# A change to a kernel

A Trainium2 kernel in raw Bass. Each change is traced through the code before it is run; then its result is given, and at the end why.

## The inputs

From the reference program:

~~~python
D_MODEL = 1024
BATCH = 1
SEQ = 512
DEPTH = 2
N_MIXERS = 2
ROPE_THETA = 500000.0
RMS_EPS = 1e-6
Q_BLOCK = 128
MLA_HEADS = 16
MLA_NOPE = 128
MLA_ROPE = 64
MLA_V = 128
MLA_QK = MLA_NOPE + MLA_ROPE
MLA_Q_LORA = 384
MLA_KV_LORA = 256
MLA_IN = MLA_Q_LORA + MLA_KV_LORA + MLA_ROPE + MLA_HEADS * MLA_V
NSA_HEADS = 16
NSA_GROUPS = 4
NSA_HPG = NSA_HEADS // NSA_GROUPS
NSA_DK = 96
NSA_DV = 64
NSA_ROT = NSA_DK // 4
CMP_LEN = 32
CMP_STRIDE = 16
SEL_LEN = 64
N_SELECT = 16
WINDOW = 512
NSA_Q_BLOCK = 64
SEL_FORCE = 1e4
NSA_SIZES = (NSA_HEADS * NSA_DK,
             NSA_GROUPS * NSA_DK, NSA_GROUPS * NSA_DV,
             NSA_GROUPS * NSA_DK, NSA_GROUPS * NSA_DV,
             NSA_GROUPS * NSA_DK, NSA_GROUPS * NSA_DV,
             3 * NSA_HEADS, NSA_HEADS * NSA_DV)
NSA_IN = sum(NSA_SIZES)
kernel_name = "hybrid_mla_nsa_gated_trunk"
_drawn_inputs = setup_inputs
def setup_inputs(seed: int = 0) -> dict:
    key = jax.random.key(seed)
    k = jax.random.split(key, 24)
    n_mla = (DEPTH + N_MIXERS - 1) // N_MIXERS
    n_nsa = (DEPTH + N_MIXERS - 2) // N_MIXERS
    def dense(kk, shape):
        return jax.random.normal(kk, shape, jnp.float32) * shape[-2] ** -0.5
    def gain(kk, shape):
        return 1.0 + 0.05 * jax.random.normal(kk, shape, jnp.float32)
    x = jax.random.normal(k[0], (BATCH, SEQ, D_MODEL), jnp.float32)
    offsets = jax.random.randint(k[1], (BATCH, 1), 0, 1024, dtype=jnp.int32)
    positions = offsets + jnp.arange(SEQ, dtype=jnp.int32)[None, :]
    return {
        "x": x,
        "positions": positions,
        "norm_g": gain(k[2], (DEPTH, D_MODEL)),
        "mla_w_in": dense(k[3], (n_mla, D_MODEL, MLA_IN)),
        "mla_g_cq": gain(k[4], (n_mla, MLA_Q_LORA)),
        "mla_w_uq": dense(k[5], (n_mla, MLA_Q_LORA, MLA_HEADS * MLA_QK)),
        "mla_g_ckv": gain(k[6], (n_mla, MLA_KV_LORA)),
        "mla_w_ukv": dense(k[7], (n_mla, MLA_KV_LORA, MLA_HEADS * (MLA_NOPE + MLA_V))),
        "mla_g_q": gain(k[8], (n_mla, MLA_QK)),
        "mla_g_k": gain(k[9], (n_mla, MLA_QK)),
        "mla_w_out": dense(k[10], (n_mla, MLA_HEADS * MLA_V, D_MODEL)),
        "nsa_w_in": dense(k[11], (n_nsa, D_MODEL, NSA_IN)),
        "nsa_g_q": gain(k[12], (n_nsa, NSA_DK)),
        "nsa_g_k": gain(k[13], (n_nsa, 3, NSA_DK)),
        "nsa_pe_k": 0.02 * jax.random.normal(k[14], (n_nsa, CMP_LEN, NSA_DK), jnp.float32),
        "nsa_w1_k": dense(k[15], (n_nsa, CMP_LEN * NSA_DK, NSA_DK)),
        "nsa_w2_k": dense(k[16], (n_nsa, NSA_DK, NSA_DK)),
        "nsa_pe_v": 0.02 * jax.random.normal(k[17], (n_nsa, CMP_LEN, NSA_DV), jnp.float32),
        "nsa_w1_v": dense(k[18], (n_nsa, CMP_LEN * NSA_DV, NSA_DV)),
        "nsa_w2_v": dense(k[19], (n_nsa, NSA_DV, NSA_DV)),
        "nsa_w_out": dense(k[20], (n_nsa, NSA_HEADS * NSA_DV, D_MODEL)),
    }
def setup_inputs(seed=0):
    import zlib
    import numpy as np
    out = dict(_drawn_inputs(seed))
    spreads = {}
    factors = {'norm_g': 3.798,
     'mla_g_cq': 8.0,
     'mla_g_ckv': 7.961,
     'mla_g_q': 8.0,
     'mla_g_k': 8.0,
     'nsa_g_q': 8.0,
     'nsa_g_k': 8.0,
     'nsa_pe_k': 8.0,
     'nsa_pe_v': 64.0}
    for name, (base, spread) in spreads.items():
        noise = np.random.default_rng([zlib.crc32(name.encode()), seed]).standard_normal(out[name].shape)
        drawn = base * np.exp(spread * noise) if base else spread * noise
        out[name] = __import__('jax').numpy.asarray(drawn.astype(out[name].dtype))
    for name, factor in factors.items():
        out[name] = (out[name] * factor).astype(out[name].dtype)
    return out
~~~

## The kernel

This version passes the check below. Parts that the changes do not touch are left out, as marked.

~~~python
from contextlib import ExitStack
import numpy as np
import concourse.bass as bass
from concourse import mybir
F32 = mybir.dt.float32
F32R = mybir.dt.float32r
BF16 = mybir.dt.bfloat16
I32 = mybir.dt.int32
ACT = mybir.ActivationFunctionType
ALU = mybir.AluOpType
AX = mybir.AxisListType
P = 128
SEQ, DM = 512, 1024
NT = SEQ // P
EPS = 1e-6
# ... lines 16 to 21 stand in the diff
CQ, CKV = 384, 256
KQ, KKV = CQ // P, CKV // P
CC = CQ + CKV + ROPE
ZZ = H * DV0
HALF0 = ROPE // 2
# ... lines 27 to 29 left out
G, HPG, DK, DV = 4, 4, 96, 64
ROT = DK // 4
HALF1 = ROT // 2
LCMP, STRIDE = 32, 16
NCMP = (SEQ - LCMP) // STRIDE + 1
NC = 32
# ... lines 36 to 45 left out
KP = 4
CW = 512
# ... lines 48 to 52 left out
class Order:
    def __init__(self, eng, sem):
        self.eng, self.sem, self.n, self.base = eng, sem, 0, 0
    def link(self, ins):
        ins.then_inc(self.sem, 1)
        self.n += 1
        self.eng.wait_ge(self.sem, self.base + self.n)
    def enter(self, i, steps):
        self.start, self.steps = self.base + self.n, steps
        self.base, self.n = self.start + i * steps, 0
    def leave(self, trips):
        assert self.n == self.steps, (self.n, self.steps)
        self.base, self.n = self.start + trips * self.steps, 0
# ... lines 66 to 69 left out
def trunk(nc, x, positions, inv_freq, norm_g, mla_w_in, mla_g_cq, mla_w_uq, mla_g_ckv, mla_w_ukv,
          mla_g_q, mla_g_k, mla_w_out, nsa_w_in, nsa_g_q, nsa_g_k, nsa_pe_k, nsa_w1_k, nsa_w2_k,
          nsa_pe_v, nsa_w1_v, nsa_w2_v, nsa_w_out, out):
    with ExitStack() as whole:
        names = set()
        def sem(name):
            assert name not in names
            names.add(name)
            return whole.enter_context(nc.semaphore(name))
        def sb(ctx, name, shape, dt=F32):
            return ctx.enter_context(nc.sbuf_tensor(name, shape, dt))
        keep = lambda name, shape, dt=F32: sb(whole, name, shape, dt)
        whole.enter_context(nc.allow_non_contiguous_dma(reason="gains and positions are short"))
        bank = [whole.enter_context(nc.psum_tensor(f"bank{b}", [P, 512], F32)) for b in range(8)]
# ... lines 84 to 92 stand in the diff
        gq0 = keep("gq0", [P, QK])
        gk0 = keep("gk0", [P, QK])
        gq1 = keep("gq1", [P, DK])
        gk1 = keep("gk1", [P, 3, DK])
        w_raw = [keep(f"w_raw{s}", [P, KP, CW]) for s in range(2)]
        w_hi = [keep(f"w_hi{s}", [P, KP, CW], F32R) for s in range(2)]
        w_lo = [keep(f"w_lo{s}", [P, KP, CW], F32R) for s in range(2)]
# ... lines 100 to 109 left out
        def hi_piece(act, g, slot, round_, width):
# ... lines 111 to 113 left out
            nc.scalar.activation(w_hi[slot][:, :, 0:width], w_raw[slot][:, :, 0:width],
                                 ACT.Copy).then_inc(w_hi_made, 1)
# ... lines 116 to 119 left out
        def first_pieces(w, col0, width):
            rows = w.rearrange("(k p) c -> p k c", p=P)
            return [rows[:, j * KP:(j + 1) * KP, col0:col0 + width] for j in range(2)]
        def stream(ctx, loops, act_hi, act_lo, evacuate, loaded, split, ahead, behind):
# ... lines 124 to 142 left out
            def load(sp):
                def one(entry, c, j):
                    w, col0, width, chunks, what, ppc, p0, a0 = entry
                    rows = w.rearrange("(k p) c -> p k c", p=P)
# ... lines 147 to 168 left out
            def products(pe):
                for w, col0, width, chunks, what, ppc, p0, a0 in plan:
                    def chunk(c):
                        for j in range(ppc):
                            pe.wait_ge(w_lo_made, p0 + c * ppc + j + 1)
                            for t in range(NT):
# ... lines 175 to 177 left out
                                for k in range(KP):
                                    kt = j * KP + k
                                    tok = slice(t * P, (t + 1) * P)
# ... lines 181 to 201 left out
        def transpose_block(ctx, tag, src, kt, gain, dst_hi, dst_lo, norm=None, piece=None):
# ... lines 203 to 211 left out
            def _(act):
                o = Order(act, act_o)
                for t in range(NT if norm else 0):
                    for s, (c0, width) in enumerate(norm):
                        o.link(nc.scalar.activation(junk[:, 0:width], src[:, t, c0:c0 + width], ACT.Square,
                                                    scale=float(width) ** -0.5, accum_out=ms[:, t, s:s + 1]))
                if piece:
                    hi_piece(act, piece_base[0], 0, piece_base[0] // 2, piece)
                for k in range(kt):
                    act.wait_ge(turned, k + 1)
                    nc.scalar.activation(dst_hi[:, k, :], bank[k % 8][:, :], ACT.Copy,
                                         scale=gain[:, k:k + 1] if gain is not None else 1.0
# ... lines 224 to 280 left out
            def _(dve):
                evacuation(dve)
        g_cols = keep("g_cols", [P, 32])
        g_x = [g_cols[:, 0:8], g_cols[:, 8:16]]
# ... lines 285 to 291 stand in the diff
        kvr = at_slab("kvr", 32, [P, NT, KVR + GW])
        gates = kvr[:, :, KVR:KVR + GW]
        kT_hi = at_slab("kT_hi", 104, [DK + 2, 2, G, SEQ], F32R)
        kT_lo = at_slab("kT_lo", 120, [DK, 2, G, SEQ], F32R)
        v_diag = at_slab("v_diag", 53, [P, G, NT, DV])
        kcT = at_slab("kcT", 57, [DK, 2, G, NC], F32R)
        with ExitStack() as layer:
            z_sb = at_slab("z_sb", 0, [P, NT, ZZ])
            with ExitStack() as ctx:
                place = lambda name, off, shape, dt=F32: nc.alloc_sbuf_tensor_at(name, shape, dt, offset=slab_at + 32 * KB + off)
# ... lines 302 to 307 left out
                negmax = place("negmax", 21 * KB + 128, [P, 2, NT])
# ... lines 309 to 316 left out
                c_sb = place("c_sb", 54 * KB, [P, NT, CC])
                junk_x = place("junk_x", 65 * KB, [P, DM])
                junk_c = place("junk_c", 69 * KB, [P, CQ])
                rot_pe = place("rot_pe", 71 * KB, [P, 4, NT, HALF0])
                pos_i = place("pos_i", 75 * KB, [P, NT + 1], I32)
                pos_f = place("pos_f", 75 * KB + 32, [P, NT + 1])
                freq = place("freq", 75 * KB + 64, [P, FREQS])
                ang = place("ang", 76 * KB, [P, (NT + 1) * FREQS])
                turns = place("turns", 77 * KB, [P, (NT + 1) * FREQS])
                red = place("red", 78 * KB, [P, (NT + 1) * FREQS])
# ... lines 327 to 332 stand in the diff
                rot = place("rotq", 92 * KB, [P, 4, 2, HALF0])
                sq_junk = place("sq_junk", 93 * KB, [P, 2 * QK + NOPE])
                prob = place("prob", 95 * KB, [P, 2, SEQ])
                probT = place("probT", 99 * KB, [P, 2, SEQ])
# ... lines 337 to 351 left out
                score_bank, pt_bank, o_bank = [bank[0], bank[1]], bank[2], bank[3]
                x_bank = [bank[6], bank[7]]
# ... lines 354 to 361 left out
                s_done, max_done, exp_done = sem("s_done"), sem("max_done"), sem("exp_done")
# ... lines 363 to 432 left out
                def _(sp):
# ... lines 434 to 465 left out
                    for g in range(G):
                        sp.dma_start(pos_i[g * NC:g * NC + NCMP, NT:NT + 1],
                                      positions[0, LCMP - 1:SEQ].rearrange("(n s) -> n s", n=1).rearrange("n s -> s n")
                                      [0:SEQ - LCMP + 1:STRIDE, :]).then_inc(pos_loaded, 16)
                    sp.dma_start(freq[:, :], row(inv_freq).to_broadcast([P, FREQS])).then_inc(pos_loaded, 16)
                    sp.dma_start(gq0[:, :], row(mla_g_q[0]).to_broadcast([P, QK])).then_inc(gains_loaded, 16)
                    sp.dma_start(gk0[:, :], row(mla_g_k[0]).to_broadcast([P, QK])).then_inc(gains_loaded, 16)
                    sp.dma_start(gq1[:, :], row(nsa_g_q[0]).to_broadcast([P, DK])).then_inc(gains_loaded, 16)
                    for b in range(3):
                        sp.dma_start(gk1[:, b, :], row(nsa_g_k[0, b]).to_broadcast([P, DK])).then_inc(gains_loaded, 16)
# ... lines 476 to 502 left out
                    for g in range(1, NM):
                        mid_piece(g)
                        if g == OUT_PIECES + 2:
                            sp.wait_ge(m_done, NT * OUT_PIECES)
                            for dst, src in ((pek[:, :], nsa_pe_k[0]), (pev[:, :], nsa_pe_v[0]),
                                             (w2k[:, :], nsa_w2_k[0]), (w2v[:, :], nsa_w2_v[0])):
                                sp.dma_start(dst, src).then_inc(small_in, 16)
                            sp.dma_start(w1k[:, :, :], nsa_w1_k[0].rearrange("(l d) e -> d l e", d=DK)).then_inc(w1k_in, 16)
                            sp.dma_start(w1v[:, :, :], nsa_w1_v[0].rearrange("(l d) e -> d l e", d=DV)).then_inc(w1v_in, 16)
                        if g == OUT_PIECES + 14:
                            sp.wait_ge(cmp_out, 1)
                            sp.wait_ge(cleared, 2)
                            for i in range(NT):
                                sp.dma_start(v_diag[i * NC:(i + 1) * NC, :, i, :], vcmp[:, :, :]).then_inc(spread, 16)
# ... lines 517 to 524 left out
                def _(pe):
# ... lines 526 to 537 left out
                    def product(n, t, kt):
                        width = chunks[n][1]
                        tok, k, s = slice(t * P, (t + 1) * P), kt % KP, kt // KP
# ... lines 541 to 585 left out
                    def project_q(m):
# ... lines 587 to 597 left out
                        tok = slice(t * P, (t + 1) * P)
# ... lines 599 to 602 left out
                    def project_kv(m):
# ... lines 604 to 614 left out
                        tok = slice(t * P, (t + 1) * P)
# ... lines 616 to 619 left out
                    def turn(m):
# ... lines 621 to 627 left out
                        dst = x_bank[m % 2]
# ... lines 629 to 634 left out
                    def scores(s):
# ... lines 636 to 639 left out
                        if s > 1:
                            pe.wait_ge(exp_done, s - 1)
                        tok, keys = slice(i * P, (i + 1) * P), slice(0, (i + 1) * P)
                        hi, lo = qkT_hi[a], qkT_lo[a]
                        dst = score_bank[i % 2][:, keys]
# ... lines 645 to 651 stand in the diff
                        pe.wait_ge(exp_done, s + 1)
                        if s:
                            pe.wait_ge(pt_ready, s)
                        for j in range(i + 1):
# ... lines 656 to 683 left out
                    def turn_o(k):
                        if k == 0:
                            pe.wait_ge(q_scaled, H // 2 * NT)
# ... lines 687 to 703 left out
                    def mid_product(g, t, k, high, low):
                        w, k0, c0, width = mid[g]
                        kt, tok = k0 + k, slice(t * P, (t + 1) * P)
# ... lines 707 to 709 left out
                    def out_products():
                        for g in range(OUT_J):
                            pe.wait_ge(m_lo, g + 1)
                            for k in range(KP):
                                kt = g * KP + k
                                pe.wait_ge(o_lo_made, kt + 1)
                                for t in range(NT):
                                    if kt == 0 and t == NT - 1:
                                        pe.wait_ge(o_free, 4 * H + 1)
# ... lines 719 to 829 left out
                def _(act):
# ... lines 831 to 847 left out
                    def silu_z(n, t):
                        act.wait_ge(a_done, NT * n + t + 1)
                        c0, width = chunks[n][0] - CC, chunks[n][1]
                        nc.scalar.activation(z_sb[:, t, c0:c0 + width], bank[t][:, 0:width], ACT.Silu,
                                             scale=ms_x[:, t:t + 1]).then_inc(z_left, 1)
# ... lines 853 to 911 left out
                    def q_stats(m):
# ... lines 913 to 915 left out
                        for c in range(2):
                            last = nc.scalar.activation(sq_junk[:, c * QK:(c + 1) * QK], q_of(m)[:, c * QK:(c + 1) * QK], ACT.Square,
                                                        scale=float(QK) ** -0.5, accum_out=ms_q[:, m % NT, c:c + 1])
                        last.then_inc(q_squares, 1)
                    def kv_stats(m):
# ... lines 921 to 925 left out
                        nc.scalar.activation(sq_junk[:, 2 * QK:], kv_of(m)[:, 0:NOPE], ACT.Square,
                                             scale=float(QK) ** -0.5, accum_out=ms_k[:, m % NT:m % NT + 1]).then_inc(k_squares, 1)
# ... lines 928 to 934 left out
                    def exponential(s):
                        act.wait_ge(max_done, s + 1)
                        a, i = s // NT % 2, s % NT
                        keys = (i + 1) * P
# ... lines 939 to 941 left out
                    def probs_out(s):
                        act.wait_ge(t_done, s + 1)
                        i = s % NT
                        nc.scalar.activation(probT[:, i % 2, 0:(i + 1) * P], pt_bank[:, 0:(i + 1) * P],
                                             ACT.Copy).then_inc(pt_ready, 1)
# ... lines 947 to 965 left out
                    def mid_high(g):
                        act.wait_ge(m_landed[g % 2], 16 * (g // 2 + 1))
                        if g < 2:
                            act.wait_ge(kv_done, NT * (H - 1 + g))
                            act.wait_ge(q_done, NT * (H // 2 - 1 + g))
# ... lines 971 to 973 left out
                        nc.scalar.activation(w_hi[g % 2][:, :, 0:width], w_raw[g % 2][:, :, 0:width],
                                             ACT.Copy).then_inc(m_hi, 1)
                    def o_high(k):
                        act.wait_ge(o_turned, k + 1)
                        nc.scalar.activation(o_hi[:, k, :], bank[4 + k % 4][:, :], ACT.Copy).then_inc(o_hi_made, 1)
                    def x1_high(k):
                        act.wait_ge(x1_turned, k + 1)
                        nc.scalar.activation(h1_hi[:, k, :], bank[4 + k % 4][:, :], ACT.Copy,
                                             scale=g_x[1][:, k:k + 1]).then_inc(h1_hi_made, 1)
# ... lines 983 to 1023 left out
                    def k_high(u):
                        act.wait_ge(kt_turned, u + 1)
                        nc.scalar.activation(kT_hi[0:DK, u // G, u % G, :], bank[4 + u % G][0:DK, :], ACT.Copy).then_inc(kt_hi, 1)
                    def middle():
# ... lines 1028 to 1058 left out
                        for s in range(2 * NIN):
# ... lines 1060 to 1062 left out
                            if s == 2 * NIN - 1:
                                act.wait_ge(w_landed[0], 16)
                                act.wait_ge(m_done, NT * (NM - 1))
                                nc.scalar.activation(w_hi[0][:, :, :], w_raw[0][:, :, :], ACT.Copy).then_inc(w_hi_made, 1)
# ... lines 1067 to 1076 left out
                    def tanh():
                        act.wait_ge(n_left, 4 * NT)
                        nc.scalar.activation(gates, gates, ACT.Tanh, scale=0.5).then_inc(gate_act, 1)
                    def kc_high():
                        act.wait_ge(kt_turned, 2 * G + 1)
                        nc.scalar.activation(kcT[:, 0, :, :], bank[4][0:DK, 0:P].rearrange("p (g n) -> p g n", g=G),
                                             ACT.Copy).then_inc(kt_hi, 1)
# ... lines 1084 to 1090 left out
                def _(pool):
# ... lines 1092 to 1094 left out
                    nc.gpsimd.memset(minus_half[:, :], -0.5)
                    oa.link(nc.gpsimd.memset(zeros[:, :], 0.0))
                    z = zeros[:, 0:P]
                    nc.gpsimd.affine_select(out=ident[:, :], in_=z, compare_op=ALU.not_equal, fill=1.0,
# ... lines 1099 to 1105 stand in the diff
                                            pattern=[[P, NT], [-STRIDE, NC]], channel_multiplier=1
                                            ).then_inc(made, 1)
                    def lo(g):
                        pool.wait_ge(a_hi, g + 1)
# ... lines 1110 to 1114 left out
                    oa.link(nc.gpsimd.tensor_scalar(ms_x[:, :], ms_x[:, :], EPS, None, ALU.add))
# ... lines 1116 to 1127 left out
                    def q_factor(m):
                        pool.wait_ge(q_squares, m + 1)
                        at = ms_q[:, m % NT, :]
                        o.link(nc.gpsimd.tensor_tensor(at, at, kpe_ms[:, m % NT, 0:1].to_broadcast([P, 2]), ALU.add))
                        nc.gpsimd.tensor_tensor(at, at, minus_half[:, 0:2], ALU.pow).then_inc(q_factors, 1)
                    def k_factor(m):
                        t = m % NT
                        pool.wait_ge(k_squares, m + 1)
                        at = ms_k[:, t:t + 1]
                        o.link(nc.gpsimd.tensor_tensor(at, at, kpe_ms[:, t, 1:2], ALU.add))
                        nc.gpsimd.tensor_tensor(at, at, minus_half[:, 0:1], ALU.pow).then_inc(k_factors, 1)
                        pool.wait_ge(k_factors, m + 1)
                        nc.gpsimd.tensor_tensor(kn[:, m % QRING, 0:2 * ROPE].rearrange("p (c d) -> p c d", c=2),
                                                kpe_sb[:, t:t + 1, :].to_broadcast([P, 2, ROPE]),
                                                at.unsqueeze(1).to_broadcast([P, 2, ROPE]), ALU.mult).then_inc(k_rotated, 1)
                    def rotate(m):
# ... lines 1144 to 1156 left out
                        nc.gpsimd.tensor_tensor(both(HALF0), twice(2), twice(3), ALU.add).then_inc(q_rotated, 1)
# ... lines 1158 to 1199 left out
                def _(dve):
# ... lines 1201 to 1226 left out
                    nc.vector.tensor_scalar(quarter[:, :], quarter[:, :], -1.0, float(np.pi / 2), ALU.mult,
                                            ALU.add).then_inc(table_ready, 1)
# ... lines 1229 to 1299 left out
                    def low(m):
                        dve.wait_ge(x_hi, m + 1)
                        hi, lo, t = qkT_hi[m // NT % 2], qkT_lo[m // NT % 2], m % NT
                        at, src = slice(t * P, (t + 1) * P), x_bank[m % 2]
# ... lines 1304 to 1320 left out
                    def gate(s):
                        h, i = s // NT, s % NT
                        dve.wait_ge(exp_done, s + 1)
                        o.link(nc.vector.reciprocal(rinv[:, i:i + 1], rowsum[:, h % 2, i:i + 1]))
                        dve.wait_ge(pv_done, s + 1)
                        at = z_sb[:, i, h * DV0:(h + 1) * DV0]
# ... lines 1327 to 1354 left out
                    def x1_leave(c):
                        for t in range(NT):
                            dve.wait_ge(m_done, NT * (OUT_J * c + OUT_J - 1) + t + 1)
                            at = x_sb[:, t, c * CW:(c + 1) * CW]
                            nc.vector.tensor_tensor(at, bank[t][:, :], at, ALU.add).then_inc(x1_left, 1)
# ... lines 1360 to 1384 left out
                    def bias_k():
                        dve.wait_ge(hidk_done, 1)
                        nc.vector.tensor_copy(biask[:, :], bank[4][0:DK, G * NC:G * NC + 1]).then_inc(bias_copied, 1)
                    def bias_v():
                        dve.wait_ge(hidv_done, 1)
                        nc.vector.tensor_copy(biasv[:, :], bank[6][0:DV, G * NC:G * NC + 1]).then_inc(bias_copied, 1)
# ... lines 1391 to 1394 left out
                    def k_low(u):
                        dve.wait_ge(kt_hi, u + 1)
                        nc.vector.tensor_tensor(kT_lo[:, u // G, u % G, :], bank[4 + u % G][0:DK, :],
                                                kT_hi[0:DK, u // G, u % G, :].bitcast(F32), ALU.subtract).then_inc(kt_lo, 1)
# ... lines 1399 to 1402 left out
                    def average(n):
                        gn = item[n][3]
                        dve.wait_ge(squared1, n + 1)
                        nc.vector.tensor_reduce(mean[:, n, 0:gn], sq[n % 3][:, 0:gn * DK].rearrange("p (g d) -> p g d", g=gn),
                                                AX.X, ALU.add).then_inc(averaged1, 1)
                    def norm(n):
                        src, gain, t, gn = item[n]
                        dve.wait_ge(factor1, n + 1)
                        for g in range(gn):
                            at = src[:, g * DK:(g + 1) * DK]
                            last = nc.vector.scalar_tensor_tensor(at, at, mean[:, n, g:g + 1], gain, ALU.mult, ALU.mult)
                        last.then_inc(scaled1, 1)
                    def halves(n):
                        gn = item[n][3]
                        at = item[n][0].rearrange("p (g d) -> p g d", g=gn)
# ... lines 1418 to 1430 left out
                    def rotate1(n):
# ... lines 1432 to 1434 left out
                        nc.vector.tensor_tensor(a2, ro[2], ro[3], ALU.add).then_inc(normed1, 1)
# ... lines 1436 to 1454 left out
        with ExitStack() as layer:
            z_sb = z1
            with ExitStack() as ctx:
                U = 6
                block_of = [(0, (0,)), (0, (1,)), (1, (0,)), (1, (1,)), (2, (0, 1)), (3, (0, 1))]
                tile_of = [(0, (0, 1)), (1, (0, 1)), (2, (0,)), (2, (1,)), (3, (0,)), (3, (1,))]
                left_of = lambda j: SEQ - j * P
                at_of, cols = {}, 0
                for j, branches in block_of:
                    for b in branches:
                        at_of[j, b] = cols
                        cols += left_of(j)
                probT = [at_slab(f"probT1_{a}", 10 * a, [P, cols]) for a in range(2)]
                qT_hi = [at_slab(f"qT_hi{a}", 20 + 2 * a, [DK + 2, SEQ], F32R) for a in range(2)]
                qT_lo = [at_slab(f"qT_lo{a}", 24 + 2 * a, [DK, SEQ], F32R) for a in range(2)]
                o_sw = at_slab("o_sw", 28, [P, NT, 2, DV])
                o_c = at_slab("o_c", 30, [P, NT, DV])
# ... lines 1472 to 1478 stand in the diff
                c_coef = at_slab("c_coef", 59, [P, NT])
                first_bank, score_bank, x_bank = bank[0:2], bank[2:5], bank[7]
                o_most = bank[5][:, 0:3 * 2 * DV1].rearrange("p (i b d) -> p i b d", i=3, b=2)
                o_last = bank[6][:, 0:2 * DV1].rearrange("p (b d) -> p b d", b=2)
                cv_at = bank[6][:, 2 * DV1:2 * DV1 + NT * DV]
                q_turned, q_hi, q_lo, rows_set = sem("q_turned1"), sem("q_hi1"), sem("q_lo1"), sem("rows_set1")
                f_done, max_done, m_turned, m_in = sem("f_done1"), sem("max_done1"), sem("m_turned1"), sem("m_in1")
# ... lines 1486 to 1492 stand in the diff
                    def turn_q(n):
                        if n:
                            pe.wait_ge(m_in, n)
                        for t in range(NT):
                            last = nc.tensor.transpose(x_bank[0:DK, t * P:(t + 1) * P],
                                                       qs[:, t, n * DK:(n + 1) * DK], ident[:, :])
                        last.then_inc(q_turned, 1)
                    def first_scores(n, u):
                        a, k = n % 2, U * n + u
                        i, branches = tile_of[u]
                        tok, keys = slice(i * P, (i + 1) * P), (i + 1) * P
                        if u == 0:
# ... lines 1505 to 1516 stand in the diff
                            pe.wait_ge(ct_ready, n)
# ... lines 1518 to 1524 stand in the diff
                        a, g = n % 2, n // HPG
                        j, keys = block_of[u][0], slice(block_of[u][0] * P, (block_of[u][0] + 1) * P)
                        left = left_of(j)
                        dst = score_bank[(U * n + u) % 3][:, w * left:(w + 1) * left]
                        nc.tensor.matmul(dst, kT_hi[0:DK, b, g, keys], qT_lo[a][:, j * P:], start=True, stop=False)
                        nc.tensor.matmul(dst, kT_lo[:, b, g, keys], qT_hi[a][0:DK, j * P:], start=False, stop=False)
                    def large_term(n, u, w, b):
                        a, g = n % 2, n // HPG
# ... lines 1533 to 1540 stand in the diff
                            pe.wait_ge(exp_done, k - 2)
                        for w, b in enumerate(block_of[u][1]):
                            small_terms(n, u, w, b)
                            last = large_term(n, u, w, b)
                        last.then_inc(s_done, 1)
                    def start_scores(n):
                        pe.wait_ge(q_lo, n + 1)
                        for u in range(2):
                            k = U * n + u
                            if k >= 3:
                                pe.wait_ge(exp_done, k - 2)
                            small_terms(n, u, 0, u)
                        pe.wait_ge(m_in, n + 1)
                        if n == 0:
                            pe.wait_ge(rows_set, 1)
                        for u in range(2):
                            large_term(n, u, 0, u).then_inc(s_done, 1)
                    def compressed_scores(n):
                        a = n % 2
                        pe.wait_ge(q_lo, min(n + 2, H))
                        for i in range(NT):
                            tok = slice(i * P, (i + 1) * P)
                            dst = x_bank[:, i * 2 * NC:(i + 1) * 2 * NC]
                            nc.tensor.matmul(dst, qT_hi[a][0:DK, tok], kcT[:, :, n // HPG, :], start=True, stop=False)
                            last = nc.tensor.matmul(dst[:, 0:NC], qT_lo[a][:, tok], kcT[:, 0, n // HPG, :],
                                                    start=False, stop=True)
                        last.then_inc(c_done, 1)
                    def turn_compressed(n):
                        pe.wait_ge(c_exp, n + 1)
                        nc.tensor.transpose(x_bank[:, 0:P], c_e[:, :, :].rearrange("p i n -> p (i n)"),
                                            ident[:, :]).then_inc(ct_done, 1)
                    def compressed_values(n):
                        pe.wait_ge(ct_ready, n + 1)
# ... lines 1574 to 1580 stand in the diff
                            pe.wait_ge(o_left, 2 * n)
                            pe.wait_ge(cv_left, n)
                        for b in range(2):
                            c0 = (VS, VW)[b] + n // HPG * DV1
                            for j in range(i + 1):
                                at = at_of[j, b] + (i - j) * P
                                last = nc.tensor.matmul(o_most[:, i, b, :] if i < 3 else o_last[:, b, :],
                                                        probT[n % 2][:, at:at + P], kvr[:, j, c0:c0 + DV1],
# ... lines 1589 to 1592 left out
                    for u in range(U):
                        first_scores(0, u)
                    turn_max(0)
                    for n in range(H):
                        more = n + 1 < H
                        start_scores(n)
                        if more:
                            turn_q(n + 1)
                        scores(n, 2)
                        scores(n, 3)
                        values(n, 0)
                        scores(n, 4)
                        if more:
                            first_scores(n + 1, 0)
                            first_scores(n + 1, 1)
                        scores(n, 5)
                        compressed_scores(n)
                        values(n, 1)
                        if more:
                            first_scores(n + 1, 2)
                            first_scores(n + 1, 3)
                        values(n, 2)
                        turn_compressed(n)
# ... lines 1616 to 1623 left out
                def _(act):
                    def high(n):
                        act.wait_ge(q_turned, n + 1)
                        nc.scalar.activation(qT_hi[n % 2][0:DK, :], x_bank[0:DK, :], ACT.Copy).then_inc(q_hi, 1)
                    def exponential(n, u):
                        k = U * n + u
                        j, branches = block_of[u]
                        wide = len(branches) * left_of(j)
                        at = at_of[j, branches[0]]
                        act.wait_ge(s_done, k + 1)
                        nc.scalar.activation(probT[n % 2][:, at:at + wide], score_bank[k % 3][:, 0:wide],
# ... lines 1635 to 1641 stand in the diff
                        exponential(n, 0)
                        exponential(n, 1)
                        if n + 1 < H:
                            high(n + 1)
                        for u in range(2, U):
# ... lines 1647 to 1649 left out
                        if n + 1 < H:
                            max_row(n + 1)
                @block.gpsimd
                def _(pool):
# ... lines 1654 to 1666 stand in the diff
                    def low(n):
                        dve.wait_ge(q_hi, n + 1)
                        nc.vector.tensor_tensor(qT_lo[n % 2][:, :], x_bank[0:DK, :], qT_hi[n % 2][0:DK, :].bitcast(F32),
                                                ALU.subtract).then_inc(q_lo, 1)
                    def maximum(n, u):
                        k = U * n + u
# ... lines 1673 to 1682 stand in the diff
                        o.link(nc.vector.tensor_tensor(c_s[:, :, :], two[:, :, 0, :], cmask[:, :, :], ALU.add))
                        nc.vector.tensor_tensor(c_s[:, :, :], two[:, :, 1, :], c_s[:, :, :], ALU.add).then_inc(c_left, 1)
                        dve.wait_ge(c_left, n + 1)
                        o.link(nc.vector.tensor_reduce(c_max[:, :], c_s[:, :, :], AX.X, ALU.max))
                        o.link(nc.vector.tensor_scalar(c_max[:, :], c_max[:, :], FLOOR, None, ALU.max))
                        nc.vector.tensor_tensor(c_s[:, :, :], c_s[:, :, :],
                                                c_max[:, :].unsqueeze(2).to_broadcast([P, NT, NC]),
# ... lines 1690 to 1698 left out
                    def compressed_turned(n):
                        dve.wait_ge(ct_done, n + 1)
                        nc.vector.tensor_copy(c_eT[:, :], x_bank[:, 0:P]).then_inc(ct_ready, 1)
                    def leave(n, tiles, acc, done):
# ... lines 1703 to 1705 left out
                        if n and tiles.start == 0:
                            dve.wait_ge(mixed, n)
# ... lines 1708 to 1740 left out
            with ExitStack() as ph:
# ... lines 1742 to 1745 left out
                with ExitStack() as ctx:
                    def evacuate(what, t, c0, width, acc):
                        at = x_sb[:, t, bass.ds(c0, width)]
# ... lines 1749 to 1776 left out
~~~

## The check

Each version is built for the chip and then run in the instruction-level simulator with its race detector on. The run must end, and the outputs must be finite and agree with the reference within bounds. A version can fail by a data race, a semaphore race, a deadlock, NaN or inf, wrong values, a read of memory that it has not written, or a refusal by the build. The simulator fills memory that was never written with NaN and refuses most reads of bytes that still belong to an earlier tile.

## Change 1, to the kernel above

~~~diff
--- before.py
+++ after.py
@@ -16,6 +16,7 @@
 THETA = 500000.0
 NEG = -1e30
 FLOOR = -1e20
+LEAST = -3e38
 H = 16
 NOPE, ROPE, DV0 = 128, 64, 128
 QK = NOPE + ROPE
@@ -84,9 +85,9 @@
         x_sb = keep("x_sb", [P, NT, DM])
         ident = keep("ident", [P, P])
         identb = keep("identb", [P, P], BF16)
-        causal = keep("causal", [P, P], BF16)
+        band = keep("band", [P, SEQ], BF16)
+        causal = band[:, SEQ - P:SEQ]
         cmask = keep("cmask", [P, NT, NC])
-        zeros = keep("zeros", [P, NT * NC])
         minus_half = keep("minus_half", [P, 16])
         tcos = keep("tcos", [P, NT + 1, FREQS])
         tsin = keep("tsin", [P, NT + 1, FREQS])
@@ -285,7 +286,7 @@
         g_c = g_cols[:, 16:16 + KQ + KKV]
         KB = 1024
         slab_at = nc.sbuf_base
-        keep("slab", [P, 136 * KB // 4 + 192])
+        keep("slab", [P, 136 * KB // 4 + 144])
         at_slab = lambda name, kb, shape, dt=F32: nc.alloc_sbuf_tensor_at(name, shape, dt, offset=slab_at + int(kb * KB))
         z1 = at_slab("z1", 88, [P, NT, Z1])
         qs = at_slab("qs", 64, [P, NT, QW])
@@ -327,6 +328,7 @@
                 quarter = place("quarter", 79 * KB, [P, (NT + 1) * FREQS])
                 g_rows = place("g_rows", 80 * KB, [32, P])
                 warm = place("warm", 81 * KB, [P, P])
+                zeros = place("zeros", 82 * KB, [P, NT * NC])
                 qkT_hi = [place(f"qkT_hi{a}", (54 + 8 * a) * KB, [P, 4, SEQ], F32R) for a in range(2)]
                 qkT_lo = [place(f"qkT_lo{a}", (70 + 8 * a) * KB, [P, 3, SEQ], F32R) for a in range(2)]
                 kn = place("kn", 86 * KB, [P, QRING, WIDE])
@@ -645,7 +647,7 @@
                         mm3(nc, dst, (hi[:, 0, tok], lo[:, 0, tok]), (hi[:, 2, keys], lo[:, 1, keys]), start=True, stop=False)
                         nc.tensor.matmul(dst, hi[:, 1, tok], hi[:, 3, keys], start=False, stop=False)
                         nc.tensor.matmul(dst, hi[:, 1, tok], lo[:, 2, keys], start=False, stop=False)
-                        nc.tensor.matmul(score_bank[i % 2][:, tok], identb[:, :], causal[:, :], start=False,
+                        nc.tensor.matmul(score_bank[i % 2][:, tok], identb[:, :], causal, start=False,
                                          stop=True).then_inc(s_done, 1)
                     def turn_probs(s):
                         i = s % NT
@@ -1099,7 +1101,8 @@
                                             base=0, pattern=[[-1, P]], channel_multiplier=1).then_inc(made, 1)
                     nc.gpsimd.affine_select(out=identb[:, :], in_=z, compare_op=ALU.not_equal, fill=1.0,
                                             base=0, pattern=[[-1, P]], channel_multiplier=1)
-                    nc.gpsimd.affine_select(out=causal[:, :], in_=z, compare_op=ALU.is_ge, fill=NEG,
+                    nc.gpsimd.memset(band[:, 0:SEQ - P], 0.0)
+                    nc.gpsimd.affine_select(out=causal, in_=z, compare_op=ALU.is_ge, fill=NEG,
                                             base=0, pattern=[[-1, P]], channel_multiplier=1)
                     nc.gpsimd.affine_select(out=cmask[:, :, :], in_=z.rearrange("p (i n) -> p i n", n=NC),
                                             compare_op=ALU.is_ge, fill=NEG, base=-(LCMP - 1),
@@ -1472,7 +1475,8 @@
                 c_s = at_slab("c_s", 31, [P, NT, NC])
                 c_e = at_slab("c_e", 31.5, [P, NT, NC])
                 c_eT = at_slab("c_eT", 58, [P, P])
-                negmax = at_slab("negmax1", 58.5, [P, 2, NT, 2])
+                rowmax = at_slab("rowmax1", 58.5, [P, 2, NT, 2])
+                scored = [at_slab(f"scored{a}", 60 + 2 * a, [P, SEQ]) for a in range(2)]
                 coef = at_slab("coef1", 58.625, [P, NT, 2])
                 c_max = at_slab("c_max", 58.75, [P, NT])
                 c_sum = at_slab("c_sum", 58.875, [P, NT])
@@ -1486,7 +1490,7 @@
                 s_done, exp_done, pv_done, o_left = sem("s_done1"), sem("exp_done1"), sem("pv_done1"), sem("o_left")
                 c_done, c_left, c_shift, c_exp, ct_done, ct_ready, cv_done, cv_left = (sem(n) for n in (
                     "c_done", "c_left", "c_shift", "c_exp", "ct_done", "ct_ready", "cv_done", "cv_left"))
-                mixed, dve_s, pool_s = sem("mixed"), sem("dve_o2"), sem("pool_o2")
+                masked, mixed, dve_s, pool_s = sem("masked"), sem("mixed"), sem("dve_o2"), sem("pool_o2")
                 block = ctx.enter_context(nc.Block())
                 @block.tensor
                 def _(pe):
@@ -1505,12 +1509,10 @@
                             pe.wait_ge(q_hi, n + 1)
                         if k >= 2:
                             pe.wait_ge(max_done, k - 1)
-                        for w, b in enumerate(branches):
-                            dst = first_bank[k % 2][:, w * keys:(w + 1) * keys]
-                            nc.tensor.matmul(dst, qT_hi[a][0:DK, tok], kT_hi[0:DK, b, n // HPG, 0:keys],
-                                             start=True, stop=False)
-                            last = nc.tensor.matmul(dst[:, tok], identb[:, :], causal[:, :], start=False, stop=True)
-                        last.then_inc(f_done, 1)
+                        b0, nb = branches[0], len(branches)
+                        nc.tensor.matmul(first_bank[k % 2][:, 0:nb * keys].rearrange("p (b c) -> p b c", b=nb),
+                                         qT_hi[a][0:DK, tok], kT_hi[0:DK, b0:b0 + nb, n // HPG, 0:keys],
+                                         start=True, stop=True).then_inc(f_done, 1)
                     def turn_max(n):
                         pe.wait_ge(max_done, U * n + U)
                         if n:
@@ -1518,7 +1520,7 @@
                         else:
                             pe.wait_ge(q_lo, 1)
                         for i in range(NT):
-                            last = nc.tensor.transpose(x_bank[0:2, i * P:(i + 1) * P], negmax[:, n % 2, i, :],
+                            last = nc.tensor.transpose(x_bank[0:2, i * P:(i + 1) * P], rowmax[:, n % 2, i, :],
                                                        ident[:, :])
                         last.then_inc(m_turned, 1)
                     def small_terms(n, u, w, b):
@@ -1533,8 +1535,8 @@
                         j, keys = block_of[u][0], slice(block_of[u][0] * P, (block_of[u][0] + 1) * P)
                         left, rows = left_of(j), DK + 1 + b
                         dst = score_bank[(U * n + u) % 3][:, w * left:(w + 1) * left]
-                        nc.tensor.matmul(dst, kT_hi[0:rows, b, g, keys], qT_hi[a][0:rows, j * P:], start=False, stop=False)
-                        return nc.tensor.matmul(dst[:, 0:P], causal[:, :], identb[:, :], start=False, stop=True)
+                        return nc.tensor.matmul(dst, kT_hi[0:rows, b, g, keys], qT_hi[a][0:rows, j * P:], start=False,
+                                                stop=True)
                     def scores(n, u):
                         k = U * n + u
                         if k >= 3:
@@ -1574,7 +1576,7 @@
                         nc.tensor.matmul(cv_at, c_eT[:, :], v_diag[:, n // HPG, :, :].rearrange("p i d -> p (i d)"),
                                          start=True, stop=True).then_inc(cv_done, 1)
                     def values(n, i):
-                        pe.wait_ge(exp_done, U * n + (2, 4, 5, 6)[i])
+                        pe.wait_ge(masked, NT * n + i + 1)
                         if n and i == 0:
                             pe.wait_ge(o_left, 2 * n - 1)
                         if n and i == 3:
@@ -1635,7 +1637,8 @@
                                              ACT.Exp).then_inc(exp_done, 1)
                     def max_row(n):
                         act.wait_ge(m_turned, n + 1)
-                        nc.scalar.activation(qT_hi[n % 2][DK:DK + 2, :], x_bank[0:2, :], ACT.Copy).then_inc(m_in, 1)
+                        nc.scalar.activation(qT_hi[n % 2][DK:DK + 2, :], x_bank[0:2, :], ACT.Copy,
+                                             scale=-1.0).then_inc(m_in, 1)
                     high(0)
                     max_row(0)
                     for n in range(H):
@@ -1654,13 +1657,26 @@
                     o = Order(pool, pool_s)
                     o.link(nc.gpsimd.memset(kT_hi[DK:DK + 2, :, :, :].bitcast(F32), 1.0))
                     nc.gpsimd.memset(kT_hi[DK:DK + 1, 1, :, :].bitcast(F32), 0.0).then_inc(rows_set, 1)
-                    for n in range(H):
+                    def mask(n, j):
+                        pool.wait_ge(exp_done, U * n + (2, 4, 5, 6)[j])
+                        at, left = at_of[j, 0], left_of(j)
+                        diagonal = probT[n % 2][:, at:at + 2 * left].rearrange("p (b c) -> p b c", b=2)[:, :, 0:P]
+                        nc.gpsimd.affine_select(out=diagonal, in_=diagonal, compare_op=ALU.is_ge, fill=0.0, base=0,
+                                                pattern=[[0, 2], [1, P]], channel_multiplier=-1).then_inc(masked, 1)
+                    def mix(n):
                         pool.wait_ge(o_left, 2 * n + 2)
                         pool.wait_ge(cv_left, n + 1)
                         o.link(nc.gpsimd.tensor_tensor(o_c[:, :, :], o_c[:, :, :], o_sw[:, :, 0, :], ALU.add))
                         o.link(nc.gpsimd.tensor_tensor(o_c[:, :, :], o_c[:, :, :], o_sw[:, :, 1, :], ALU.add))
                         at = z_sb[:, :, n * DV:(n + 1) * DV]
                         nc.gpsimd.tensor_tensor(at, o_c[:, :, :], at, ALU.mult).then_inc(mixed, 1)
+                    for n in range(H):
+                        mask(n, 0)
+                        if n:
+                            mix(n - 1)
+                        for j in range(1, NT):
+                            mask(n, j)
+                    mix(H - 1)
                 @block.vector
                 def _(dve):
                     o = Order(dve, dve_s)
@@ -1673,10 +1689,13 @@
                         i, branches = tile_of[u]
                         keys = (i + 1) * P
                         dve.wait_ge(f_done, k + 1)
-                        b0, nb = branches[0], len(branches)
-                        nc.vector.tensor_reduce(negmax[:, n % 2, i, b0:b0 + nb],
-                                                first_bank[k % 2][:, 0:nb * keys].rearrange("p (b c) -> p b c", b=nb),
-                                                AX.X, ALU.max, negate=True).then_inc(max_done, 1)
+                        if k >= 2:
+                            dve.wait_ge(max_done, k - 1)
+                        for w, b in enumerate(branches):
+                            last = nc.vector.tensor_tensor_reduce(
+                                scored[k % 2][:, w * keys:(w + 1) * keys], first_bank[k % 2][:, w * keys:(w + 1) * keys],
+                                band[:, SEQ - keys:SEQ], 1.0, LEAST, ALU.add, ALU.max, rowmax[:, n % 2, i, b:b + 1])
+                        last.then_inc(max_done, 1)
                     def compressed_max(n):
                         dve.wait_ge(c_done, n + 1)
                         two = x_bank[:, 0:NT * 2 * NC].rearrange("p (i s n) -> p i s n", i=NT, s=2)
~~~

### Trace

1. The hunks, in order.
 - `LEAST = -3e38` is a new constant.
 - `causal` becomes a view of `band` [P, 512] bf16, and the kept `zeros` goes.
 - The slab shrinks by 48 words.
 - `zeros` is placed at 82 KB of the first phase's area.
 - The first phase's `causal` operand is respelled.
 - Pool adds a memset of `band[:, 0:384]`.
 - `negmax` becomes `rowmax` at slab 58.5, and `scored` appears at slab 60 and 62.
 - Semaphore `masked` is new.
 - `first_scores` becomes one matmul with no mask.
 - `turn_max` reads `rowmax`.
 - `large_term` loses its mask matmul.
 - `values` waits on `masked`.
 - `max_row` gains `scale=-1.0`.
 - Pool gains `mask` and reorders `mix`.
 - `maximum` uses `tensor_tensor_reduce`.

2. Kept space. `band` is 1024 B against 256 B for the old `causal`, which adds 768. `zeros` gives back 4*32*4 = 512 B. The slab gives back 48*4 = 192 B. Net growth is 64 B per partition. `kT_lo` starts at 120 KB and takes 2*4*512*4 = 16 KB, so it ends at 136 KB, inside the slab's 136 KB + 576 B. The full total cannot be formed from the printed lines, and the growth is small.

3. `zeros` at 82 KB. It occupies 82 to 82.5 KB of the area. `warm` ends at 81.5 KB. `qkT_lo[1]` spans 78 to 84 KB, so it overlaps. Does `low(m)` overwrite it while Pool still reads `z`? `low` writes slot 1 only from m = 4, and waits for `x_hi`. The turned data includes Pool's rotated key part (`k_rotated`), issued on Pool after every `affine_select`. The PE wait that links them lies in left-out lines, but the last `affine_select` also increments `made`. No printed line exposes a race here.

4. Slab 58 to 64. `c_eT` takes 58 to 58.5. `rowmax` takes 2*4*2*4 = 64 B, before `coef` at 58.625. `c_coef` ends just past 59. `scored` takes 2 KB each, 60 to 64, and `qs` begins at 64. `v_diag` ends at 57 and `kcT` at 58. No printed tensor of this phase shares 60 to 64.

5. The `band` contents. Columns 0..383 are zero, and columns 384..511 hold 0 where p - c >= 0 and NEG elsewhere. `band[:, SEQ - keys:SEQ]` with keys = 128 is the triangle alone. With keys = 384 it is 256 zeros and then the triangle, which sits on the query tile's own keys. The slice is right for i = 0, 1, 2 and 3. The memset is on Pool in the earlier block, and its first Vector reader is in a later block.

6. `first_scores`. For u = 1 (i = 1, both branches) the output is [128, 2, 256], 512 fp32, exactly one bank. For u = 2 it is [128, 1, 384], and for u = 5 [128, 1, 512]. The moving view `kT_hi[0:DK, b0:b0 + nb, g, 0:keys]` has the same shape. One start=True covers all columns. Reuse of the bank still waits `max_done, k - 1`, meaning item k-2 is finished.

7. `maximum`. The inputs are one PSUM tensor and one SBUF tensor; the Trainium skill allows VectorE at most one tensor input from PSUM, and that holds. `scored[k % 2]` was last written by item k-2, closed by `dve.wait_ge(max_done, k - 1)`. The two branches write disjoint halves and different `rowmax` elements. The maximum is over real keys, since NEG keeps the masked ones down and LEAST is finite in fp32. `scale=-1.0` in `max_row` restores the sign that `negate=True` gave. Row DK+1 of the key side serves branch 1, with row DK zeroed, as before.

8. `mask` geometry. The `at_of` starts are 0 and 512 for j = 0, 1024 and 1408 for j = 1, 1792 and 2048 for j = 2, 2304 and 2432 for j = 3. The two branches are adjacent with pitch `left`, so the rearranged view hits both diagonals. Keys are partitions and queries columns; keeping c - p >= 0 is causal. For n = 0, j = 0 it waits `exp_done` 2, and for j = 3 it waits 6, the last exponential of the head. For n = 15, j = 3 it waits 96.

9. `values(n, i)` waits `masked` 4n + i + 1, which covers every block j <= i that it reads. For n = 0, i = 3 that is 4, and for n = 15, i = 3 it is 64. Masking happens before the ones column sums, so denominators would also be right. Reuse of `probT[n % 2]` rests on ACT's wait on `s_done`, raised by matmuls issued after `values` (the call of `values(n, 3)` is in left-out lines), and `values` now follows the mask.

10. Could Pool's order deadlock? `mix(n-1)` sits before `mask(n, 1)` and needs `o_left` 2n and `cv_left` n. For n = 1 it needs head 0's last values, and `values(1, 1)` waits `masked` 6 behind it. The PE tail of each head and the Vector loop that calls `leave` are left out, so the placement cannot be checked. No printed line closes a cycle.

11. What does removing the diagonal term from `large_term` do before Pool reaches the data? The PE now leaves s(q, k) - max(q) in the score bank for k > q also, where max(q) covers only k <= q. ACT then applies a plain Exp, as shown by `ACT.Exp).then_inc(exp_done, 1)`. Formerly NEG made the result 0.
 For query 0 in tile 0 the maximum is s(0, 0) alone. The 127 masked keys are compared against that single score.

12. Magnitude. `nsa_g_q` and `nsa_g_k` carry factor 8 around 1. Normalized q and k entries have rms near 8, so a 96-long dot product of independent vectors has spread about 64*sqrt(96). Exp shows no scale, so any 1/sqrt(96) must already be in the operands; with it the spread is about 64, without it larger. The largest of 127 such scores is near +160, so its difference from a typical s(0, 0) is well over 88.7, where fp32 exp overflows. Sixteen heads, two branches and many early queries make this unavoidable.

13. Does the later select close it? `affine_select` with fill 0.0 replaces the diagonal's masked entries before `values`, so as a true select it would give finite outputs. It does not prevent +inf from being written to `probT` by ACT first. In step 11's example that is exp(100 or more), an infinity on the way.

14. Weighing. Layouts, counts and the mask direction hold on the printed lines; the left-out DVE and PE tails leave a small deadlock risk. The certain event, on any schedule, is an infinite exponential in head 0's first diagonal block, ahead of the mask. If infinities in intermediates are tolerated, the version could pass; the forecast is that the run is stopped by inf at the Exp.

Verdict before the run: it produces NaN or inf (chance of passing: 27 in 100).

### Result

The version produced NaN or inf.

~~~text
NonfiniteError: dt.float32@bank2_set:[[512, 128], [1, 512]]_acted has 47 nonfinite elements, 0.07171630859375%
~~~

## Trying a fix

Steps 11 and 12 found this. `bank2` is `score_bank[0]`, and `_acted` is the output of Exp; 47 of 128*512 elements is the printed 0.0717%. The repair must lower masked scores before Exp, which Pool cannot do in PSUM, so the diagonal term of `large_term` returns.

~~~diff
--- before.py
+++ after.py
@@ -1536,6 +1536,6 @@
                         left, rows = left_of(j), DK + 1 + b
                         dst = score_bank[(U * n + u) % 3][:, w * left:(w + 1) * left]
-                        return nc.tensor.matmul(dst, kT_hi[0:rows, b, g, keys], qT_hi[a][0:rows, j * P:], start=False,
-                                                stop=True)
+                        nc.tensor.matmul(dst, kT_hi[0:rows, b, g, keys], qT_hi[a][0:rows, j * P:], start=False, stop=False)
+                        return nc.tensor.matmul(dst[:, 0:P], causal, identb[:, :], start=False, stop=True)
                     def scores(n, u):
                         k = U * n + u
~~~

NEG again reaches every entry with key above query before `s_done`, so Exp gives 0 there and Pool's select repeats zeros. The single `first_scores` matmul, the `band` maximum and the `masked` handover stay. No count or space changes. The remaining risk is what the early stop hid: a wait cycle through `mix`, whose partners stand in left-out lines, or a race on `probT`. Both look unlikely. Chance of passing: 82 in 100.

The patched version passed the check.

The run confirms that the restored diagonal term cures the infinities, and that no wait cycle or `probT` race followed in the simulator; the version was not run on a chip. It gives up one aim of the change, a `large_term` without its mask matmul. Pool's `mask` now only repeats zeros, so the values do not need it. The wait on `masked` in `values` cannot simply be dropped, because it now carries the wait on `exp_done` that `values` had before the change; without `mask`, that earlier wait would do.

## Why change 1 failed

A row maximum bounds only the scores that it was taken over. The maximum subtracted through `max_row` covers permitted keys, because `maximum` adds `band`, so any other score can exceed it by more than fp32 exp can hold, unless it is lowered before `ACT.Exp`. Before the change the `causal` matmul of `large_term` did that ahead of `s_done`.

The rule against nonfinite values is the message's. On a chip the select might discard the infinities; harm there is open (not run).

The trace in hindsight. Steps 11 and 12 decided it, and both hold on their main point. Recounted: 64*sqrt(96) is about 627, and 2.5 spreads of 64 give 160. The message settles step 14's doubt whether an infinite intermediate is tolerated: it is refused at the activation. Step 12 guessed that 1/sqrt(96) sits in the operands; those lines are left out. Step 3's ordering of `zeros`, step 9's reuse of `probT` and step 10's Pool order also rested on left-out lines. The patched version keeps all three as the change had them, and it passed.

To carry over. When a mask moves from before an exponential to after it, check whether the subtracted maximum still bounds the masked scores; if it covers permitted keys only, estimate their excess against about 88.7 in fp32.
